# A change to a kernel

A Trainium2 kernel in raw Bass. Each change is traced through the code before it is run; then its result is given, and at the end why.

## The inputs

From the reference program:

~~~python
D_MODEL = 1024
BATCH = 1
SEQ = 512
DEPTH = 2
SB_HEAD_DIM = 64
SB_HEADS = D_MODEL // 128
SB_WIDTH = SB_HEADS * SB_HEAD_DIM
BLOCK_Q = 128
RET_HEADS = D_MODEL // 256
RET_QK_DIM = 128
RET_V_DIM = 2 * RET_QK_DIM
RET_QK_WIDTH = RET_HEADS * RET_QK_DIM
RET_V_WIDTH = RET_HEADS * RET_V_DIM
RET_CHUNK = 128
ROPE_BASE = 10000.0
SPLIT_SIZES = (SB_WIDTH, SB_WIDTH, SB_WIDTH,
               RET_QK_WIDTH, RET_QK_WIDTH, RET_V_WIDTH,
               RET_V_WIDTH,
               2 * D_MODEL)
IN_COLS = sum(SPLIT_SIZES)
SPLIT_POINTS = tuple(int(v) for v in np.cumsum(SPLIT_SIZES)[:-1])
D_FF = ((8 * D_MODEL // 3 + 127) // 128) * 128
CONV_WIDTH = 3
EPS = 1e-6
kernel_name = "hybrid_stickbreaking_retention_convffn"
_drawn_inputs = setup_inputs
def setup_inputs(seed: int = 0) -> dict:
    key = jax.random.key(seed)
    ks = jax.random.split(key, 16)
    f32 = jnp.float32
    def dense(k, shape, fan_in):
        return jax.random.normal(k, shape, f32) * fan_in ** -0.5
    def gain(k, shape):
        return 1.0 + 0.02 * jax.random.normal(k, shape, f32)
    return {
        "x": jax.random.normal(ks[0], (BATCH, SEQ, D_MODEL), f32),
        "attn_norm": gain(ks[1], (DEPTH, D_MODEL)),
        "w_in": dense(ks[2], (DEPTH, D_MODEL, IN_COLS), D_MODEL),
        "b_gate": 0.02 * jax.random.normal(ks[3], (DEPTH, 2 * D_MODEL), f32),
        "sb_w_out": dense(ks[4], (DEPTH, SB_WIDTH, D_MODEL), SB_WIDTH),
        "ret_norm": gain(ks[5], (DEPTH, RET_V_WIDTH)),
        "ret_w_out": dense(ks[6], (DEPTH, RET_V_WIDTH, D_MODEL), RET_V_WIDTH),
        "w_o": dense(ks[7], (DEPTH, D_MODEL, D_MODEL), D_MODEL),
        "ffn_norm": gain(ks[8], (DEPTH, D_MODEL)),
        "w_up": dense(ks[9], (DEPTH, D_MODEL, 2 * D_FF), D_MODEL),
        "conv_w": dense(ks[10], (DEPTH, CONV_WIDTH, D_FF), CONV_WIDTH),
        "conv_b": 0.02 * jax.random.normal(ks[11], (DEPTH, D_FF), f32),
        "w_down": dense(ks[12], (DEPTH, D_FF, D_MODEL), D_FF),
        "final_norm": gain(ks[13], (D_MODEL,)),
    }
def setup_inputs(seed=0):
    import zlib
    import numpy as np
    out = dict(_drawn_inputs(seed))
    spreads = {}
    factors = {'b_gate': 8.0, 'ret_norm': 5.769, 'ffn_norm': 2.809, 'conv_b': 3.518, 'final_norm': 2.749}
    for name, (base, spread) in spreads.items():
        noise = np.random.default_rng([zlib.crc32(name.encode()), seed]).standard_normal(out[name].shape)
        drawn = base * np.exp(spread * noise) if base else spread * noise
        out[name] = __import__('jax').numpy.asarray(drawn.astype(out[name].dtype))
    for name, factor in factors.items():
        out[name] = (out[name] * factor).astype(out[name].dtype)
    return out
~~~

## The kernel

This version passes the check below. Parts that the changes do not touch are left out, as marked.

~~~python
from contextlib import ExitStack
import concourse.bass as bass
from concourse import mybir
ALU = mybir.AluOpType
ACT = mybir.ActivationFunctionType
F32 = mybir.dt.float32
F32R = mybir.dt.float32r
BF16 = mybir.dt.bfloat16
P = 128
S = 512
D = 1024
DEPTH = 2
KT = D // P
TT = S // P
SB_HEADS = 8
SB_PAIRS = SB_HEADS // 2
RET_HEADS = 4
FT = 22
EPS = 1e-6
RING = 4
SLAB = 1024
AHEAD = 3
V_SLABS = 12
IN_UNITS = 20
# ... lines 25 to 29 left out
SLABS = DOWN0 + FT
SLOT_USES = [(SLABS - s + RING - 1) // RING for s in range(RING)]
WO_TILE = 2 * (IN_UNITS + 8)
UP_TILE = WO_TILE + 8
DOWN_TILE = UP_TILE + 2 * FT
TILES = DOWN_TILE + 8
TILE_CREDIT = 8
SLOT_CREDIT = RING
PAR_ATTN, PAR_FFN, PAR_RET, PAR_BG, PAR_CONV = 0, 8, 16, 24, 40
NPAR = PAR_CONV + 4 * FT
BLK = {0: 0, 1: 512, 3: 896, 2: 1024}
WIDTH = {c: S - P * c for c in range(TT)}
ECOLS = 1280
DECS = 2 * S + RET_HEADS
CHUNK_DECAY = [(1.0 - 2.0 ** (-5 - r)) ** P for r in range(RET_HEADS)]
QK_AT = {17 + 3 * h if h else 16: h for h in range(SB_HEADS)}
TURN_AT = {19 + 3 * h: h for h in range(SB_HEADS)}
PV_AT = {20 + 3 * h: h for h in range(SB_HEADS)}
RA_AT = {42 + 3 * r: r for r in range(RET_HEADS)}
RB_AT = {43 + 3 * r: r for r in range(RET_HEADS)}
RC_AT = {44 + 3 * r: r for r in range(RET_HEADS)}
RT_AT = {45 + 3 * r if r < RET_HEADS - 1 else 55: r for r in range(RET_HEADS)}
NORM1_AT = 3
GR_TILE, GATE_TILE = 16, 24
SILU_AT = 42
SIGMOID_AT = {46: range(0, 10), 51: range(10, 16)}
DVE_OUT = 6
EARLY = 2
HALF = SLAB // 2
WARM_UP = 8
def unit_at(i):
    if V_SLABS <= i < YA0 and (i - V_SLABS) % 2 == 1:
        j = (i - V_SLABS) // 2
        for kind, first, n in (("qk", 0, 4), ("rot", 4, 4), ("gr", 8, 4), ("gate", 12, 8)):
# ... lines 64 to 72 left out
def trunk(nc, xt, wts, par, consts, rope, decay, out):
    with ExitStack() as ctx:
        def sem(name):
            return ctx.enter_context(nc.semaphore(name))
        at = [(nc.sbuf_base + 31) // 32 * 32]
        def sb(name, shape, dt, where=None):
            n = 1
            for s in shape[1:]:
                n *= s
            size = n * {BF16: 2, mybir.dt.uint8: 1}.get(dt, 4)
            if where is None:
                where = at[0]
                at[0] += (size + 31) // 32 * 32
            return nc.alloc_sbuf_tensor_at(name, shape, dt, offset=where)
        K = 1024
        x = sb("x", [P, KT, S], F32)
        u_hi = sb("u_hi", [P, KT, S], F32R)
        u_lo = sb("u_lo", [P, KT, S], F32R)
        w_hi = sb("w_hi", [P, RING, SLAB], F32R)
        ring_at = at[0]
        w_raw = sb("w_raw", [P, RING, SLAB], F32)
        w_lo = sb("w_lo", [P, RING, SLAB], F32R, ring_at)
        rinv = sb("rinv", [P, S], F32)
        pars = sb("pars", [P, DEPTH * NPAR + KT], F32)
        cst = sb("cst", [P, 3, P], F32)
        idf, onesf, halff = cst[:, 0, :], cst[:, 1, :], cst[:, 2, 0:TT]
        epsw = cst[:, 2, TT:2 * TT]
        epsf = cst[:, 2, TT:TT + 1]
        mark = sb("mark", [P, ECOLS], mybir.dt.uint8)
        live = sb("live", [P, P], BF16)
        rcol = sb("rcol", [P, TT], F32)
# ... lines 104 to 106 left out
        rstd = sb("rstd", [P, 2, TT], F32)
        M = at[0]
        QK, VS, RQK, VR_, SG_, G_ = M, M + 16 * K, M + 32 * K, M + 48 * K, M + 64 * K, M + 80 * K
        TMP = M + 112 * K
        q2 = sb("q2", [P, SB_HEADS, S], F32R, QK)
        k2 = sb("k2", [P, SB_HEADS, S], F32R, G_)
        q_lo = sb("q_lo", [P, SB_PAIRS, S], F32R, G_ + 22 * K)
        qk_tmp = sb("qk_tmp", [P, 2, S], F32, SG_ + 8 * K)
        osb = sb("osb", [P, SB_PAIRS, 2, S], F32R, QK)
        otmp = sb("otmp", [P, S], F32, G_ + 30 * K)
        v2 = sb("v2", [P, TT, SB_HEADS, 2, 64], F32R, VS)
        dec = sb("dec", [P, DECS], F32, VS)
        fade = dec[:, 0:S].rearrange("p (r t) -> p r t", r=RET_HEADS)
# ... lines 120 to 131 left out
        gate = sb("gate", [P, 2 * KT, S], F32, G_)
# ... lines 133 to 139 left out
        g_hi = sb("g_hi", [P, FT, S], F32R, M)
        g_lo = sb("g_lo", [P, FT, S], F32R, M + 44 * K)
        ca = sb("ca", [P, 2, S + 8], F32, M + 88 * K)
        cb_at = M + 88 * K + 8 * (S + 8)
        cb = sb("cb", [P, 2, S], F32, cb_at)
        cc = sb("cc", [P, 2, S], F32, cb_at + 4 * K)
        warm = sb("warm", [P, 512], BF16, TMP + 5 * K)
        sq = sb("sq", [P, S], F32, TMP)
        ssum = sb("ssum", [P, S], F32, TMP + 2 * K)
        assert TMP + 9 * K <= nc.sbuf_usable_end, (TMP + 9 * K, nc.sbuf_usable_end)
        ps = ctx.enter_context(nc.psum_tensor("ps", [P, 8, 512], F32))
        psf = ps[:, :, :].rearrange("p b n -> p (b n)")
        E0 = 4 * 512
# ... lines 153 to 168 left out
        s_tile = sem("s_tile")
        s_vt = sem("s_vt")
        s_sq = sem("s_sq")
        s_nrm = sem("s_nrm")
        s_rt = sem("s_rt")
        s_r = sem("s_r")
        s_uh = sem("s_uh")
        s_ul = sem("s_ul")
        s_cs = sem("s_cs")
        s_csr = sem("s_csr")
        s_rot = sem("s_rot")
        s_qh = sem("s_qh")
        s_qd = [sem(f"s_qd{g}") for g in range(2)]
        s_ql = sem("s_ql")
        s_vl = sem("s_vl")
        s_ah = sem("s_ah")
        s_al = sem("s_al")
        s_qk = sem("s_qk")
        s_keep = sem("s_keep")
        s_beta = sem("s_beta")
        s_live = sem("s_live")
# ... lines 190 to 220 left out
        s_cv = sem("s_cv")
        s_c2 = sem("s_c2")
        s_gf = sem("s_gf")
        s_gh = sem("s_gh")
        s_gl = sem("s_gl")
        s_fsq = sem("s_fsq")
        s_gx = sem("s_gx")
        s_fin = sem("s_fin")
        s_finp = sem("s_finp")
        s_out = sem("s_out")
        s_outp = sem("s_outp")
        def pcol(l, c):
            return pars[:, bass.ds(l * NPAR + c, 1)]
        block = ctx.enter_context(nc.Block())
        @block.sync
        def _(sp):
            def load(l, slot, i):
                sp.dma_start(w_raw[:, slot, :], wts[bass.ds(l * SLABS + i, 1), :, :]
                             .rearrange("a p n -> (a p) n")).then_inc(s_land[slot], 16)
            def load_x(k):
                sp.dma_start(x[:, k, :], xt[:, k, :]).then_inc(s_x[k], 16)
            load_x(0)
            sp.dma_start(w_raw[:, 0, 0:HALF], wts[0, :, 0:HALF]).then_inc(s_head, 16)
            load_x(1)
            sp.dma_start(w_raw[:, 0, HALF:SLAB], wts[0, :, HALF:SLAB]).then_inc(s_land[0], 16)
            for i in range(1, RING):
                load(0, i, i)
                load_x(2 * i)
                load_x(2 * i + 1)
            for l in range(DEPTH):
                for i, need in enumerate((3, 4, 1, 2)):
                    if l > 0:
                        sp.wait_ge(s_free, l * SLABS + need)
                        load(l, i, i)
                with sp.Fori(1, SLABS // RING) as r:
                    for j in range(RING):
                        sp.wait_ge(s_free, l * SLABS + r * RING + j + 1)
                        load(l, j, r * RING + j)
                for i in range(SLABS // RING * RING, SLABS):
                    sp.wait_ge(s_free, l * SLABS + i + 1)
                    load(l, i % RING, i)
            for k in range(DVE_OUT):
                sp.wait_ge(s_fin, k + 1)
                sp.dma_start(out[k], gate[:, k, :]).then_inc(s_out, 16)
            sp.wait_ge(s_out, 16 * DVE_OUT)
        @block.gpsimd
        def _(pool):
            def sum_squares(count, tile_of, tiles=KT):
                for k in range(tiles):
                    pool.wait_ge(s_x[k], 16)
                    pool.wait_ge(s_tile, tile_of(k))
                    dst = ssum if k == 0 else sq
                    if k > 0:
                        pool.wait_ge(s_sq, count + 2 * k - 1)
                    nc.gpsimd.tensor_tensor(dst[:], x[:, k, :], x[:, k, :], ALU.mult).then_inc(s_sq, 1)
                    if k > 0:
                        pool.wait_ge(s_sq, count + 2 * k)
                        nc.gpsimd.tensor_tensor(ssum[:], ssum[:], sq[:], ALU.add).then_inc(s_sq, 1)
            pool.wait_ge(s_x[3], 16)
            pool.dma_start(cst[:], consts[:, 0:3, :]).then_inc(s_cst, 16)
            pool.dma_start(gate[:, 0, 0:2 * P].rearrange("p (a b) -> p a b", a=2), consts[:, 3:5, :]).then_inc(s_cst, 16)
            for k in range(1, KT):
                pool.wait_ge(s_first, k + 1)
                if k > 1:
                    pool.wait_ge(s_sq, k - 1)
                nc.gpsimd.tensor_tensor(ssum[:], gate[:, KT, :] if k == 1 else ssum[:], gate[:, KT + k, :],
                                        ALU.add).then_inc(s_sq, 1 if k < KT - 1 else 9)
            pool.wait_ge(s_cst, 32)
            nc.gpsimd.tensor_copy(live[:], gate[:, 0, P:2 * P]).then_inc(s_cc, 1)
            nc.gpsimd.memset(mark[:], 0).then_inc(s_cc, 1)
            pool.wait_ge(s_cc, 2)
            for c in range(TT):
                nc.gpsimd.tensor_copy(mark[:, BLK[c] + WIDTH[c] - P:BLK[c] + WIDTH[c]], gate[:, 0, 0:P]).then_inc(s_cc, 1)
            for l in range(DEPTH):
                if l > 0:
                    sum_squares(l * 30, lambda k: l * TILES + k + 1)
                for h in range(SB_HEADS):
                    pool.wait_ge(s_beta, l * 8 + h + 1)
                    for c in range(TT):
                        o = BLK[c] + WIDTH[c]
                        nc.gpsimd.tensor_tensor(beta[:, o - P:o], beta[:, o - P:o], live[:], ALU.mult).then_inc(s_live, 1)
                for r in range(RET_HEADS):
                    n = 4 * 2 * r + 8
                    pool.wait_ge(s_bn, l * 32 + n)
                    nc.gpsimd.tensor_tensor(rstd[:, 0, :], mv[:, :, 1], epsw, ALU.add).then_inc(s_rs, 1)
                    pool.wait_ge(s_rs, l * 8 + 2 * r + 1)
                    nc.gpsimd.tensor_tensor(rstd[:, 1, :], rstd[:, 0, :], halff, ALU.pow).then_inc(s_rs, 1)
                sum_squares(l * 30 + 15, lambda k: l * TILES + TILE_CREDIT + WO_TILE + k + 1)
            sum_squares(DEPTH * 30, lambda k: DEPTH * TILES + k + 1, 4)
            for k in (4, 5):
                pool.wait_ge(s_fsq, k - 3)
                pool.wait_ge(s_sq, DEPTH * 30 + 3 + k)
                nc.gpsimd.tensor_tensor(ssum[:], ssum[:], gate[:, KT + k, :], ALU.add).then_inc(s_sq, 1)
            pool.wait_ge(s_gx, KT - DVE_OUT)
            pool.wait_ge(s_r, DEPTH * 3 + 1)
            for k in range(DVE_OUT, KT):
                nc.gpsimd.tensor_tensor(gate[:, k, :], gate[:, k, :], rinv[:], ALU.mult).then_inc(s_finp, 1)
            for k in range(DVE_OUT, KT):
                pool.wait_ge(s_finp, k - DVE_OUT + 1)
                pool.dma_start(out[k], gate[:, k, :]).then_inc(s_outp, 16)
            pool.wait_ge(s_outp, 16 * (KT - DVE_OUT))
        @block.scalar
        def _(act):
            def split_hi(l, i, g=0):
                s = i % RING
                act.wait_ge(s_land[s], l * (16 * SLOT_USES[s]) + g * 16 + 16 * (i // RING + 1))
                nc.scalar.activation(w_hi[:, s, :], w_raw[:, s, :], ACT.Copy).then_inc(s_hi, 1)
            def slab_done(l, i, g=0):
                act.wait_ge(s_free, l * SLABS + g * 4 + (i + 1 + SLOT_CREDIT))
            def root(l, n):
                act.wait_ge(s_cst, 32)
                act.wait_ge(s_nrm, l * 3 + n + 1)
                if n == 0:
                    nc.scalar.activation(rcol[:], ps[:, 2, 0:TT], ACT.Sqrt, bias=epsf, scale=1.0 / D).then_inc(s_rt, 1)
                else:
                    nc.scalar.activation(rinv[:], ps[:, 3 if n == 1 else 4, :], ACT.Sqrt, bias=epsf,
                                         scale=1.0 / D).then_inc(s_rt, 1)
            act.dma_start(pars[:], par).then_inc(s_par, 16)
            act.wait_ge(s_warm, 1)
            nc.scalar.activation(rcol[:, 0:1], warm[:, 0:1], ACT.Sqrt)
            def u_high(k, gain):
                nc.scalar.activation(u_hi[:, k, :], x[:, k, :], ACT.Copy, scale=gain).then_inc(s_uh, 1)
            def o_high(l, h):
                b, p = 64 * (h % 2), h // 2
                act.wait_ge(s_os, l * 8 + h + 1)
                nc.scalar.activation(osb[b:b + 64, p, 0, :], otmp[b:b + 64, :], ACT.Copy).then_inc(s_oh, 1)
            def square(k):
                nc.scalar.activation(gate[:, KT + k, :], x[:, k, :], ACT.Square).then_inc(s_first, 1)
            act.wait_ge(s_head, 16)
            nc.scalar.activation(w_hi[:, 0, 0:HALF], w_raw[:, 0, 0:HALF], ACT.Copy).then_inc(s_head_hi, 1)
# ... lines 351 to 356 left out
            for l in range(DEPTH):
# ... lines 358 to 376 left out
                for i in range(UP0):
# ... lines 378 to 454 left out
                    if i in SIGMOID_AT:
                        for k in SIGMOID_AT[i]:
                            act.wait_ge(s_tile, l * TILES + TILE_CREDIT + GATE_TILE + k + 1)
                            nc.scalar.activation(gate[:, k, :], gate[:, k, :], ACT.Sigmoid,
                                                 bias=pcol(l, PAR_BG + k)).then_inc(s_gate, 1)
                root(l, 2)
                with act.Fori(0, FT // 2) as g:
                    for j in range(4):
                        split_hi(l, UP0 + j + AHEAD, g)
                        if j % 2 == 1:
                            h = j // 2
                            n = UP_TILE + 2 * h
                            act.wait_ge(s_tile, l * TILES + g * 4 + (TILE_CREDIT + n + 1))
                            f = g * 2 + h
                            nc.scalar.activation(cc[:, h, :], ca[:, h, 2:2 + S], ACT.Identity,
                                                 scale=pars[:, bass.ds(l * NPAR + g * 8 + (PAR_CONV + 4 * h + 2), 1)],
                                                 bias=pars[:, bass.ds(l * NPAR + g * 8 + (PAR_CONV + 4 * h + 3), 1)]).then_inc(s_c1, 1)
                            act.wait_ge(s_cv, l * (2 * FT) + g * 4 + (2 * h + 2))
                            nc.scalar.activation(cc[:, h, :], cc[:, h, :], ACT.Silu).then_inc(s_c2, 1)
                            act.wait_ge(s_gf, l * FT + g * 2 + (h + 1))
                            nc.scalar.activation(g_hi[:, bass.ds(f, 1), :], cb[:, h:h + 1, :], ACT.Copy).then_inc(s_gh, 1)
                for i in range(DOWN0, SLABS):
                    if i + AHEAD < SLABS:
                        split_hi(l, i + AHEAD)
                    if i == DOWN0 + 10 and l + 1 < DEPTH:
                        for k in range(EARLY):
                            act.wait_ge(s_tile, l * TILES + TILE_CREDIT + DOWN_TILE + k + 1)
                            u_high(k, pcol(l + 1, PAR_ATTN + k))
            for k in range(4, KT):
                act.wait_ge(s_tile, DEPTH * TILES + k + 1)
                nc.scalar.activation(gate[:, KT + k, :], x[:, k, :], ACT.Square).then_inc(s_fsq, 1)
            act.wait_ge(s_nrm, DEPTH * 3 + 1)
            nc.scalar.activation(rinv[:], ps[:, 4, :], ACT.Sqrt, bias=epsf, scale=1.0 / D).then_inc(s_rt, 1)
        @block.vector
        def _(dve):
            def split_lo(l, i, g=0):
                s = i % RING
                dve.wait_ge(s_hi, l * SLABS + g * 4 + (i + 1))
                nc.vector.tensor_tensor(w_lo[:, s, :], w_raw[:, s, :], w_hi[:, s, :].bitcast(F32), ALU.subtract).then_inc(s_lo, 1)
            def slab_done(l, i, g=0):
                dve.wait_ge(s_free, l * SLABS + g * 4 + (i + 1 + SLOT_CREDIT))
            def u_low(count, k, gain):
                dve.wait_ge(s_uh, count + k + 1)
                nc.vector.scalar_tensor_tensor(out=u_lo[:, k, :], in0=x[:, k, :], scalar=gain, in1=u_hi[:, k, :].bitcast(F32),
                                               op0=ALU.mult, op1=ALU.subtract).then_inc(s_ul, 1)
            def o_low(l, h):
                b, p = 64 * (h % 2), h // 2
                dve.wait_ge(s_oh, l * 8 + h + 1)
                nc.vector.tensor_tensor(osb[b:b + 64, p, 1, :], otmp[b:b + 64, :], osb[b:b + 64, p, 0, :].bitcast(F32),
                                        ALU.subtract).then_inc(s_ol, 1)
            def last_tile(l):
                dve.wait_ge(s_free, l * SLABS + SLOT_CREDIT)
                nc.vector.tensor_tensor(x[:, KT - 1, :], x[:, KT - 1, :], ps[:, 3, :], ALU.add).then_inc(s_tile, 1)
            nc.vector.memset(warm[:], 0.0).then_inc(s_warm, 1)
            nc.vector.sem_inc(s_tile, TILE_CREDIT)
            nc.vector.sem_inc(s_ol, 1)
            nc.vector.sem_inc(s_of, 1)
# ... lines 512 to 515 left out
            gain0 = pars[:, PAR_ATTN:PAR_ATTN + 1]
            nc.vector.tensor_scalar(u_hi[:, 0, :], x[:, 0, :], gain0, None, ALU.mult).then_inc(s_u0, 1)
            dve.wait_ge(s_u0, 1)
            u_low(0, 0, gain0)
# ... lines 520 to 527 left out
            for l in range(DEPTH):
# ... lines 529 to 543 left out
                for i in range(UP0):
# ... lines 545 to 615 left out
                    if u:
# ... lines 617 to 621 left out
                        for t in range(2):
# ... lines 623 to 631 left out
                            if kind == "rot":
# ... lines 633 to 638 left out
                                nc.vector.tensor_tensor(rtmp[0:64, t, :], ps[64:128, 2 * (n % 2) + t, :], cs[64:128, 1, :],
                                                        ALU.mult).then_inc(s_rot, 1)
                                nc.vector.tensor_tensor(rtmp[64:128, t, :], ps[0:64, 2 * (n % 2) + t, :], cs[0:64, 1, :],
                                                        ALU.mult).then_inc(s_tile, 1)
                                dve.wait_ge(s_rot, step + 2)
                                dve.wait_ge(s_tile, l * TILES + TILE_CREDIT + 2 * n + t + 1)
                                nc.vector.tensor_tensor(qk_r[:, h, which, :], qk_r[:, h, which, :], rtmp[:, t, :], ALU.add).then_inc(s_rot, 1)
                            if kind in ("gr", "gate"):
                                dst = sg if kind == "gr" else gate
                                nc.vector.tensor_tensor(dst[:, k, :], src, rinv[:], ALU.mult).then_inc(s_tile, 1)
                            if kind == "ya":
                                dve.wait_ge(s_gate, l * 16 + k + 1)
                                nc.vector.tensor_tensor(gate[:, k, :], gate[:, k, :], src, ALU.mult).then_inc(s_tile, 1)
                            if kind == "yb":
                                dve.wait_ge(s_gate, l * 16 + 8 + k + 1)
                                nc.vector.tensor_tensor(gate[:, 8 + k, :], gate[:, 8 + k, :], src, ALU.mult).then_inc(s_tile, 1)
                                dve.wait_ge(s_tile, l * TILES + TILE_CREDIT + 2 * n + t + 1)
                                nc.vector.tensor_tensor(gate[:, k, :], gate[:, k, :], gate[:, 8 + k, :], ALU.add).then_inc(s_m, 1)
                            if kind == "wo":
                                if i == UP0 - 1 and t == 1:
                                    slab_done(l, i)
                                nc.vector.tensor_tensor(x[:, k, :], x[:, k, :], src, ALU.add).then_inc(s_tile, 1)
                        if kind == "qk":
                            for t in range(2):
                                p = 2 * (j // 2) + t
                                for b in (0, 64):
                                    h = 2 * p + b // 64
                                    hi = (q2, k2)[j % 2][b:b + 64, h, :]
                                    lo = q_lo[b:b + 64, p, :] if j % 2 == 0 else k2[64 - b:128 - b, h, :]
                                    dve.wait_ge(s_qh, l * 16 + 4 * j + 2 * t + b // 64 + 1)
                                    nc.vector.tensor_tensor(lo, qk_tmp[b:b + 64, t, :], hi.bitcast(F32), ALU.subtract).then_inc(s_ql, 1)
                        if kind == "yb":
                            for t in range(2):
                                k = 2 * j + t
                                dve.wait_ge(s_mh, l * 8 + k + 1)
# ... lines 674 to 679 left out
                    if i in QK_AT:
# ... lines 681 to 684 left out
                        nc.vector.tensor_tensor_scan(att[:, ::-1], att[:, ::-1], mark[:, ::-1], 1.0,
                                                     ALU.mult, ALU.max).then_inc(s_scan, 1)
                        dve.wait_ge(s_live, l * 32 + 4 * h + 4)
                        dve.wait_ge(s_scan, l * 8 + h + 1)
                        nc.vector.tensor_tensor(beta[:, 0:ECOLS - 1], beta[:, 0:ECOLS - 1], att[:, 1:ECOLS],
                                                ALU.mult).then_inc(s_a, 1)
                        if h > 0:
                            o_low(l, h - 1)
                nc.vector.memset(ca[:, :, 0:2], 0.0).then_inc(s_zero, 1)
                dve.wait_ge(s_zero, l + 1)
                dve.wait_ge(s_rt, l * 3 + 3)
                nc.vector.reciprocal(rinv[:], rinv[:]).then_inc(s_r, 1)
                with dve.Fori(0, FT // 2) as g:
                    for j in range(4):
                        split_lo(l, UP0 + j + AHEAD, g)
                        if j % 2 == 1:
# ... lines 701 to 703 left out
                            dve.wait_ge(s_r, l * 3 + 3)
                            nc.vector.tensor_tensor(ca[:, h, 2:2 + S], ps[:, 2 * h, :], rinv[:], ALU.mult).then_inc(s_tile, 1)
                            dve.wait_ge(s_gl, l * FT + g * 2 + (h + 1))
                            nc.vector.tensor_tensor(cb[:, h, :], ps[:, 2 * h + 1, :], rinv[:], ALU.mult).then_inc(s_tile, 1)
                            dve.wait_ge(s_c1, l * FT + g * 2 + (h + 1))
                            nc.vector.scalar_tensor_tensor(out=cc[:, h, :], in0=ca[:, h, 1:1 + S], scalar=cw[1], in1=cc[:, h, :],
                                                           op0=ALU.mult, op1=ALU.add).then_inc(s_cv, 1)
                            dve.wait_ge(s_cv, l * (2 * FT) + g * 4 + (2 * h + 1))
                            nc.vector.scalar_tensor_tensor(out=cc[:, h, :], in0=ca[:, h, 0:S], scalar=cw[0], in1=cc[:, h, :],
                                                           op0=ALU.mult, op1=ALU.add).then_inc(s_cv, 1)
                            dve.wait_ge(s_c2, l * FT + g * 2 + (h + 1))
                            dve.wait_ge(s_tile, l * TILES + g * 4 + (TILE_CREDIT + UP_TILE + 2 * h + 2))
                            nc.vector.tensor_tensor(cb[:, h, :], cc[:, h, :], cb[:, h, :], ALU.mult).then_inc(s_gf, 1)
                            dve.wait_ge(s_gh, l * FT + g * 2 + (h + 1))
                            nc.vector.tensor_tensor(g_lo[:, bass.ds(g * 2 + h, 1), :], cb[:, h:h + 1, :],
                                                    g_hi[:, bass.ds(g * 2 + h, 1), :].bitcast(F32), ALU.subtract).then_inc(s_gl, 1)
                for i in range(DOWN0, SLABS):
                    if i + AHEAD < SLABS:
                        split_lo(l, i + AHEAD)
                    if i in (DOWN0 + 10, SLABS - 1):
                        q = (i - DOWN0) // 11
                        for t in range(4 if q == 0 else 3):
                            if q == 1:
                                dve.wait_ge(s_part, l * 4 + 2 + t)
                            else:
                                slab_done(l, i)
                            nc.vector.tensor_tensor(x[:, 4 * q + t, :], x[:, 4 * q + t, :], ps[:, 4 - 4 * q + t, :],
                                                    ALU.add).then_inc(s_tile, 1)
                        if q == 0 and l + 1 < DEPTH:
                            for t in range(EARLY):
                                u_low(l * 16 + 16, t, pcol(l + 1, PAR_ATTN + t))
            last_tile(DEPTH)
            for k in range(DVE_OUT, KT):
                dve.wait_ge(s_tile, DEPTH * TILES + k + 1)
                nc.vector.tensor_scalar(gate[:, k, :], x[:, k, :], pars[:, DEPTH * NPAR + k:DEPTH * NPAR + k + 1], None,
                                        ALU.mult).then_inc(s_gx, 1)
            dve.wait_ge(s_rt, DEPTH * 3 + 1)
            nc.vector.reciprocal(rinv[:], rinv[:]).then_inc(s_r, 1)
            dve.wait_ge(s_r, DEPTH * 3 + 1)
            for k in range(DVE_OUT):
                nc.vector.scalar_tensor_tensor(out=gate[:, k, :], in0=x[:, k, :], scalar=pars[:, DEPTH * NPAR + k:DEPTH * NPAR + k + 1],
                                               in1=rinv[:], op0=ALU.mult, op1=ALU.mult).then_inc(s_fin, 1)
        @block.tensor
        def _(pe):
            def slab_ready(l, i, g=0):
                pe.wait_ge(s_lo, l * SLABS + g * 4 + (i + 1))
            def three(dst, a_hi, a_lo, b_hi, b_lo, start, stop):
                nc.tensor.matmul(dst, a_hi, b_hi, start=start, stop=False)
                nc.tensor.matmul(dst, a_hi, b_lo, start=False, stop=False)
                return nc.tensor.matmul(dst, a_lo, b_hi, start=False, stop=stop)
            def unit_tail(slot, r_hi, r_lo, k0, pair):
                for t in range(2):
                    for kk in range(4):
                        c = kk * 256 + t * P
                        mm = three(ps[:, 2 * pair + t, :], w_hi[:, slot, c:c + P], w_lo[:, slot, c:c + P],
                                   r_hi[:, k0 + kk, :], r_lo[:, k0 + kk, :], False, kk == 3)
                    mm.then_inc(s_part if t == 0 else s_free, 1)
            def unit_slab(slot, r_hi, r_lo, k0, first, last, pair, before_k=None, before_tile=None):
                for kk in range(4):
                    if before_k:
                        before_k(k0 + kk)
                    for t in range(2):
                        if kk == 0 and first:
                            before_tile(t)
                        c = kk * 256 + t * P
                        mm = three(ps[:, 2 * pair + t, :], w_hi[:, slot, c:c + P], w_lo[:, slot, c:c + P],
                                   r_hi[:, k0 + kk, :], r_lo[:, k0 + kk, :], first and kk == 0, last and kk == 3)
                mm.then_inc(s_free, 1)
            def v_slab(slot, k0, first, last, quad, before_k, before_tile):
                for kk in range(2):
                    before_k(k0 + kk)
                    for tt in range(TT):
                        if kk == 0 and first:
                            before_tile(tt)
                        c = kk * 512
                        mm = three(ps[:, 4 * quad + tt, :], u_hi[:, k0 + kk, tt * P:(tt + 1) * P], u_lo[:, k0 + kk, tt * P:(tt + 1) * P],
                                   w_hi[:, slot, c:c + 512], w_lo[:, slot, c:c + 512], first and kk == 0, last and kk == 1)
                mm.then_inc(s_free, 1)
# ... lines 782 to 791 left out
                pe.wait_ge(s_ul, 2)
                for tt in range(TT):
                    mm = three(ps[:, 4 + tt, :], u_hi[:, 1, tt * P:(tt + 1) * P], u_lo[:, 1, tt * P:(tt + 1) * P],
                               w_hi[:, 0, HALF:SLAB], w_lo[:, 0, HALF:SLAB], False, False)
                mm.then_inc(s_free, 1)
            def scores(l, h):
                b, p = 64 * (h % 2), h // 2
                pe.wait_ge(s_ql, l * 16 + (6, 8, 14, 16)[p])
                pe.wait_ge(s_qd[p // 2], l * 32 + 32)
                if h == 0:
                    pe.wait_ge(s_vt, l * 12 + 12)
                for c in (0, 1, 3, 2):
                    t = TT - 1 - c
                    nc.tensor.matmul(psf[:, E0 + BLK[c]:E0 + BLK[c] + WIDTH[c]], q2[:, h, t * P:(t + 1) * P],
                                     k2[:, h, 0:WIDTH[c]], start=(c != 3), stop=False, skip_group_check=True)
                for c in (0, 1, 3, 2):
                    t = TT - 1 - c
                    mm = nc.tensor.matmul(psf[:, E0 + BLK[c]:E0 + BLK[c] + WIDTH[c]], q_lo[b:b + 64, p, t * P:(t + 1) * P],
                                          k2[b:b + 64, h, 0:WIDTH[c]], start=False, stop=(c != 1), skip_group_check=True)
                mm.then_inc(s_qk, 1)
            def turn(l, h):
                pe.wait_ge(s_a, l * 8 + h + 1)
                for c in (0, 1, 3, 2):
                    for t in range(c, TT):
                        o = E0 + BLK[c] + (t - c) * P
                        a = BLK[TT - 1 - t] + c * P
                        mm = nc.tensor.transpose(psf[:, o:o + P], beta[:, a:a + P], idf)
                mm.then_inc(s_turn, 1)
            def weigh(l, h):
                pe.wait_ge(s_al, l * 8 + h + 1)
                if h > 0:
                    pe.wait_ge(s_os, l * 8 + h)
                pe.wait_ge(s_vt, l * 12 + 12)
                for c in range(TT):
                    for n, a_part in enumerate((sp_hi, sp_lo)):
                        mm = nc.tensor.matmul(ps[:, 7, c * P:S], v2[:, c, h, :, :],
                                              a_part[:, BLK[c]:BLK[c] + WIDTH[c]], start=(c == 0 and n == 0),
                                              stop=(c == TT - 1 and n == 1), skip_group_check=True)
                mm.then_inc(s_pv, 1)
            def ret_scores(l, r):
                for c in range(TT - 1):
                    mm = nc.tensor.transpose(ps[:, 5, c * P:(c + 1) * P], qk_r[:, r, 1, c * P:(c + 1) * P], idf)
                mm.then_inc(s_kt, 1)
                for c in range(TT):
                    mm = nc.tensor.matmul(ps[:, 4, c * P:(c + 1) * P], qk_r[:, r, 1, c * P:(c + 1) * P],
                                          qk_r[:, r, 0, c * P:(c + 1) * P], start=True, stop=True)
                mm.then_inc(s_s, 1)
            def ret_inner(l, r):
                pe.wait_ge(s_sd, l * 4 + r + 1)
                pe.wait_ge(s_ktc, l * 4 + r + 1)
                for c in range(TT - 1):
                    mm = nc.tensor.matmul(ps[:, 5, c * 256:c * 256 + 256] if c < 2 else ps[:, 4, 0:256], k_t[:, c, :],
                                          v_r[:, r, c, :], start=True, stop=True)
                mm.then_inc(s_kv, 1)
                for j in range(TT):
                    nc.tensor.matmul(ps[:, 6 + j // 2, (j % 2) * 256:(j % 2) * 256 + 256], att[:, j * P:(j + 1) * P],
                                     v_r[:, r, j, :], start=(j % 2 == 0), stop=(j == 0), skip_group_check=True)
            def ret_cross(l, r):
                pe.wait_ge(s_qx, l * 4 + r + 1)
                pe.wait_ge(s_st, l * 8 + 2 * r + 2)
                for j in range(1, TT):
                    mm = nc.tensor.matmul(ps[:, 6 + j // 2, (j % 2) * 256:(j % 2) * 256 + 256], q_x[:, j - 1, :],
                                          state[:, j - 1, :], start=False, stop=True, skip_group_check=True)
                mm.then_inc(s_o, 1)
# ... lines 856 to 860 left out
            for l in range(DEPTH):
# ... lines 862 to 868 left out
                        def operand(k):
                            if g == 0:
                                pe.wait_ge(s_ul, l * 16 + k + 1)
                        def bank_free(tt):
                            if g == 0:
                                pe.wait_ge(s_tile, l * TILES + tt + 1)
                            elif g == 1:
                                pe.wait_ge(s_tile, l * TILES + 4 + tt + 1)
                                if tt == 2:
                                    pe.wait_ge(s_rt, l * 3 + 1)
                                if tt == 3:
                                    pe.wait_ge(s_rt, l * 3 + 2)
                            else:
                                pe.wait_ge(s_vl, l * 4 + tt + 1)
# ... lines 883 to 885 left out
                        def bank_free(t):
                            if j < 2:
                                pe.wait_ge(s_vt, l * 12 + 4 + 2 * j + t + 1)
                            else:
                                pe.wait_ge(s_tile, l * TILES + TILE_CREDIT + 2 * (j - 2) + t + 1)
# ... lines 891 to 899 left out
                        def bank_free(t):
                            pe.wait_ge(s_tile, l * TILES + TILE_CREDIT + 2 * (n - 2) + t + 1)
                        def operand(k):
                            if i < YB0:
                                pe.wait_ge(s_ol, l * 8 + 8 + 1)
                            elif i < WO0:
                                pe.wait_ge(s_orl, l * 8 + k + 1)
                            else:
                                pe.wait_ge(s_ml, l * 8 + k + 1)
# ... lines 909 to 947 left out
                def up_units(g, first):
                    for j in range(4):
                        slab_ready(l, UP0 + j, g)
                        h = j // 2
                        def bank_free(t):
                            pe.wait_ge(s_tile, l * TILES + g * 4 + (TILE_CREDIT + UP_TILE + 2 * (h - 2) + t + 1))
                        def operand(k):
                            if first:
                                pe.wait_ge(s_ul, l * 16 + 8 + k + 1)
                        unit_slab((UP0 + j) % RING, u_hi, u_lo, 4 * (j % 2), j % 2 == 0, j % 2 == 1, h, operand, bank_free)
                        if first and j == 0:
                            pe.wait_ge(s_sq, l * 30 + 30)
                            nc.tensor.matmul(ps[:, 4, :], onesf, ssum[:], start=True, stop=True).then_inc(s_nrm, 1)
                up_units(0, True)
                with pe.Fori(1, FT // 2) as g:
                    up_units(g, False)
                for i in range(DOWN0, SLABS):
# ... lines 965 to 975 left out
                    for kk in range(2):
# ... lines 977 to 979 left out
                        for t in range(4):
                            if q == 1 and f == 0:
                                pe.wait_ge(s_tile, l * TILES + TILE_CREDIT + DOWN_TILE - 4 + t + 1)
                            c = kk * 512 + t * P
                            mm = three(ps[:, 4 - 4 * q + t, :], w_hi[:, slot, c:c + P], w_lo[:, slot, c:c + P],
                                       g_hi[:, f, :], g_lo[:, f, :], f == 0, f == FT - 1)
                    mm.then_inc(s_free, 1)
            pe.wait_ge(s_sq, DEPTH * 30 + 9)
            nc.tensor.matmul(ps[:, 4, :], onesf, ssum[:], start=True, stop=False)
            for k in range(6, KT):
                pe.wait_ge(s_fsq, k - 3)
                mm = nc.tensor.matmul(ps[:, 4, :], onesf, gate[:, KT + k, :], start=False, stop=(k == KT - 1))
            mm.then_inc(s_nrm, 1)
def kernel(x, attn_norm, w_in, b_gate, sb_w_out, ret_norm, ret_w_out, w_o,
           ffn_norm, w_up, conv_w, conv_b, w_down, final_norm):
    import numpy as np
    import concourse.bacc as bacc
    from concourse.bass_utils import run_bass_kernel_spmd as run
    f32 = np.float32
    def unit_slabs(w):
        k, n = w.shape
        return w.reshape(k // 512, 4, P, n // 256, 256).transpose(3, 0, 2, 1, 4).reshape(-1, P, SLAB)
    def group_slabs(w):
        k, n = w.shape
        return w.reshape(k // 256, 2, P, n // 512, 512).transpose(3, 0, 2, 1, 4).reshape(-1, P, SLAB)
    def cols(v):
        return np.asarray(v).reshape(-1, P).T
    slabs, pars = [], []
# ... lines 1008 to 1036 left out
    scale = 128.0 ** -0.5
# ... lines 1038 to 1045 left out
        "consts": consts,
        "rope": rope,
        "decay": decay.astype(f32),
    }
    nc = bacc.Bacc("TRN2", target_bir_lowering=False, num_devices=1)
    aps = [nc.dram_tensor(n, a.shape, mybir.dt.from_np(a.dtype), kind="ExternalInput").ap() for n, a in arrays.items()]
    out = nc.dram_tensor("out", (KT, P, S), F32, kind="ExternalOutput").ap()
    trunk(nc, *aps, out)
    r = run(nc, [arrays], core_ids=[0])
    y = r.results[0]["out"]
    return np.ascontiguousarray(y.reshape(D, S).T).reshape(1, S, D)
~~~

## The check

Each version is built for the chip and then run in the instruction-level simulator with its race detector on. The run must end, and the outputs must be finite and agree with the reference within bounds. A version can fail by a data race, a semaphore race, a deadlock, NaN or inf, wrong values, a read of memory that it has not written, or a refusal by the build. The simulator fills memory that was never written with NaN and refuses most reads of bytes that still belong to an earlier tile.

## Change 1, to the kernel above

~~~diff
--- before.py
+++ after.py
@@ -53,7 +53,7 @@
 GR_TILE, GATE_TILE = 16, 24
 SILU_AT = 42
 SIGMOID_AT = {46: range(0, 10), 51: range(10, 16)}
-DVE_OUT = 6
+PIECES = [(0, 0), (1, 0), (2, 0), (3, 0), (1, 1), (2, 1), (3, 1), (0, 1)]
 EARLY = 2
 HALF = SLAB // 2
 WARM_UP = 8
@@ -86,8 +86,12 @@
             return nc.alloc_sbuf_tensor_at(name, shape, dt, offset=where)
         K = 1024
         x = sb("x", [P, KT, S], F32)
+        u_hi_at = at[0]
         u_hi = sb("u_hi", [P, KT, S], F32R)
+        xg = sb("xg", [P, KT, S], F32, u_hi_at)
+        u_lo_at = at[0]
         u_lo = sb("u_lo", [P, KT, S], F32R)
+        rows = sb("rows", [P, TT, D], F32, u_lo_at)
         w_hi = sb("w_hi", [P, RING, SLAB], F32R)
         ring_at = at[0]
         w_raw = sb("w_raw", [P, RING, SLAB], F32)
@@ -110,7 +114,8 @@
         TMP = M + 112 * K
         q2 = sb("q2", [P, SB_HEADS, S], F32R, QK)
         k2 = sb("k2", [P, SB_HEADS, S], F32R, G_)
-        q_lo = sb("q_lo", [P, SB_PAIRS, S], F32R, G_ + 22 * K)
+        q_lo = [sb(f"q_lo{p}", [P, 2, S], F32R, (SG_ + 12 * K, TMP + 5 * K, G_ + 22 * K, G_ + 26 * K)[p])
+                for p in range(SB_PAIRS)]
         qk_tmp = sb("qk_tmp", [P, 2, S], F32, SG_ + 8 * K)
         osb = sb("osb", [P, SB_PAIRS, 2, S], F32R, QK)
         otmp = sb("otmp", [P, S], F32, G_ + 30 * K)
@@ -143,7 +148,7 @@
         cb_at = M + 88 * K + 8 * (S + 8)
         cb = sb("cb", [P, 2, S], F32, cb_at)
         cc = sb("cc", [P, 2, S], F32, cb_at + 4 * K)
-        warm = sb("warm", [P, 512], BF16, TMP + 5 * K)
+        warm = sb("warm", [P, 512], BF16, G_ + 8 * K)
         sq = sb("sq", [P, S], F32, TMP)
         ssum = sb("ssum", [P, S], F32, TMP + 2 * K)
         assert TMP + 9 * K <= nc.sbuf_usable_end, (TMP + 9 * K, nc.sbuf_usable_end)
@@ -180,6 +185,7 @@
         s_qh = sem("s_qh")
         s_qd = [sem(f"s_qd{g}") for g in range(2)]
         s_ql = sem("s_ql")
+        s_qz = sem("s_qz")
         s_vl = sem("s_vl")
         s_ah = sem("s_ah")
         s_al = sem("s_al")
@@ -224,11 +230,12 @@
         s_gh = sem("s_gh")
         s_gl = sem("s_gl")
         s_fsq = sem("s_fsq")
-        s_gx = sem("s_gx")
-        s_fin = sem("s_fin")
-        s_finp = sem("s_finp")
+        s_xga = sem("s_xga")
+        s_xgd = sem("s_xgd")
+        s_xt = sem("s_xt")
+        s_find = sem("s_find")
+        s_fina = sem("s_fina")
         s_out = sem("s_out")
-        s_outp = sem("s_outp")
         def pcol(l, c):
             return pars[:, bass.ds(l * NPAR + c, 1)]
         block = ctx.enter_context(nc.Block())
@@ -259,10 +266,13 @@
                 for i in range(SLABS // RING * RING, SLABS):
                     sp.wait_ge(s_free, l * SLABS + i + 1)
                     load(l, i % RING, i)
-            for k in range(DVE_OUT):
-                sp.wait_ge(s_fin, k + 1)
-                sp.dma_start(out[k], gate[:, k, :]).then_inc(s_out, 16)
-            sp.wait_ge(s_out, 16 * DVE_OUT)
+            for n, (tt, h) in enumerate(PIECES):
+                if n % 2 == 0:
+                    sp.wait_ge(s_find, n // 2 + 1)
+                else:
+                    sp.wait_ge(s_fina, n // 2 + 1)
+                sp.dma_start(out[tt, :, h * 512:h * 512 + 512], rows[:, tt, h * 512:h * 512 + 512]).then_inc(s_out, 16)
+            sp.wait_ge(s_out, 16 * len(PIECES))
         @block.gpsimd
         def _(pool):
             def sum_squares(count, tile_of, tiles=KT):
@@ -294,6 +304,8 @@
             for l in range(DEPTH):
                 if l > 0:
                     sum_squares(l * 30, lambda k: l * TILES + k + 1)
+                for p in range(SB_PAIRS):
+                    nc.gpsimd.memset(q_lo[p][:].bitcast(F32), 0.0).then_inc(s_qz, 1)
                 for h in range(SB_HEADS):
                     pool.wait_ge(s_beta, l * 8 + h + 1)
                     for c in range(TT):
@@ -307,18 +319,10 @@
                     nc.gpsimd.tensor_tensor(rstd[:, 1, :], rstd[:, 0, :], halff, ALU.pow).then_inc(s_rs, 1)
                 sum_squares(l * 30 + 15, lambda k: l * TILES + TILE_CREDIT + WO_TILE + k + 1)
             sum_squares(DEPTH * 30, lambda k: DEPTH * TILES + k + 1, 4)
-            for k in (4, 5):
+            for k in (4, 5, 6):
                 pool.wait_ge(s_fsq, k - 3)
                 pool.wait_ge(s_sq, DEPTH * 30 + 3 + k)
                 nc.gpsimd.tensor_tensor(ssum[:], ssum[:], gate[:, KT + k, :], ALU.add).then_inc(s_sq, 1)
-            pool.wait_ge(s_gx, KT - DVE_OUT)
-            pool.wait_ge(s_r, DEPTH * 3 + 1)
-            for k in range(DVE_OUT, KT):
-                nc.gpsimd.tensor_tensor(gate[:, k, :], gate[:, k, :], rinv[:], ALU.mult).then_inc(s_finp, 1)
-            for k in range(DVE_OUT, KT):
-                pool.wait_ge(s_finp, k - DVE_OUT + 1)
-                pool.dma_start(out[k], gate[:, k, :]).then_inc(s_outp, 16)
-            pool.wait_ge(s_outp, 16 * (KT - DVE_OUT))
         @block.scalar
         def _(act):
             def split_hi(l, i, g=0):
@@ -480,11 +484,22 @@
                         for k in range(EARLY):
                             act.wait_ge(s_tile, l * TILES + TILE_CREDIT + DOWN_TILE + k + 1)
                             u_high(k, pcol(l + 1, PAR_ATTN + k))
+            nc.scalar.activation(rcol[:, 0:1], epsf, ACT.Sqrt)
+            for k in range(4):
+                act.wait_ge(s_tile, DEPTH * TILES + k + 1)
+                nc.scalar.activation(xg[:, k, :], x[:, k, :], ACT.Copy,
+                                     scale=pars[:, DEPTH * NPAR + k:DEPTH * NPAR + k + 1]).then_inc(s_xga, 1)
             for k in range(4, KT):
                 act.wait_ge(s_tile, DEPTH * TILES + k + 1)
                 nc.scalar.activation(gate[:, KT + k, :], x[:, k, :], ACT.Square).then_inc(s_fsq, 1)
             act.wait_ge(s_nrm, DEPTH * 3 + 1)
-            nc.scalar.activation(rinv[:], ps[:, 4, :], ACT.Sqrt, bias=epsf, scale=1.0 / D).then_inc(s_rt, 1)
+            nc.scalar.activation(rcol[:], ps[:, 0, 0:TT], ACT.Sqrt, bias=epsf, scale=1.0 / D).then_inc(s_rt, 1)
+            act.wait_ge(s_r, DEPTH * 3 + 1)
+            for n, (tt, h) in enumerate(PIECES):
+                if n % 2 == 1:
+                    act.wait_ge(s_xt, n + 1)
+                    nc.scalar.activation(rows[:, tt, h * 512:h * 512 + 512], ps[:, tt + 4 - 4 * h, :], ACT.Copy,
+                                         scale=rcol[:, tt:tt + 1]).then_inc(s_fina, 1)
         @block.vector
         def _(dve):
             def split_lo(l, i, g=0):
@@ -502,6 +517,10 @@
                 dve.wait_ge(s_oh, l * 8 + h + 1)
                 nc.vector.tensor_tensor(osb[b:b + 64, p, 1, :], otmp[b:b + 64, :], osb[b:b + 64, p, 0, :].bitcast(F32),
                                         ALU.subtract).then_inc(s_ol, 1)
+            def gained(k):
+                dve.wait_ge(s_tile, DEPTH * TILES + k + 1)
+                nc.vector.tensor_scalar(xg[:, k, :], x[:, k, :], pars[:, DEPTH * NPAR + k:DEPTH * NPAR + k + 1], None,
+                                        ALU.mult).then_inc(s_xgd, 1)
             def last_tile(l):
                 dve.wait_ge(s_free, l * SLABS + SLOT_CREDIT)
                 nc.vector.tensor_tensor(x[:, KT - 1, :], x[:, KT - 1, :], ps[:, 3, :], ALU.add).then_inc(s_tile, 1)
@@ -664,7 +683,9 @@
                                 for b in (0, 64):
                                     h = 2 * p + b // 64
                                     hi = (q2, k2)[j % 2][b:b + 64, h, :]
-                                    lo = q_lo[b:b + 64, p, :] if j % 2 == 0 else k2[64 - b:128 - b, h, :]
+                                    lo = q_lo[p][b:b + 64, b // 64, :] if j % 2 == 0 else k2[64 - b:128 - b, h, :]
+                                    if j % 2 == 0:
+                                        dve.wait_ge(s_qz, l * SB_PAIRS + p + 1)
                                     dve.wait_ge(s_qh, l * 16 + 4 * j + 2 * t + b // 64 + 1)
                                     nc.vector.tensor_tensor(lo, qk_tmp[b:b + 64, t, :], hi.bitcast(F32), ALU.subtract).then_inc(s_ql, 1)
                         if kind == "yb":
@@ -729,20 +750,21 @@
                                 slab_done(l, i)
                             nc.vector.tensor_tensor(x[:, 4 * q + t, :], x[:, 4 * q + t, :], ps[:, 4 - 4 * q + t, :],
                                                     ALU.add).then_inc(s_tile, 1)
+                            if q == 1 and l + 1 == DEPTH:
+                                gained(4 + t)
                         if q == 0 and l + 1 < DEPTH:
                             for t in range(EARLY):
                                 u_low(l * 16 + 16, t, pcol(l + 1, PAR_ATTN + t))
             last_tile(DEPTH)
-            for k in range(DVE_OUT, KT):
-                dve.wait_ge(s_tile, DEPTH * TILES + k + 1)
-                nc.vector.tensor_scalar(gate[:, k, :], x[:, k, :], pars[:, DEPTH * NPAR + k:DEPTH * NPAR + k + 1], None,
-                                        ALU.mult).then_inc(s_gx, 1)
+            gained(KT - 1)
             dve.wait_ge(s_rt, DEPTH * 3 + 1)
-            nc.vector.reciprocal(rinv[:], rinv[:]).then_inc(s_r, 1)
+            nc.vector.reciprocal(rcol[:], rcol[:]).then_inc(s_r, 1)
             dve.wait_ge(s_r, DEPTH * 3 + 1)
-            for k in range(DVE_OUT):
-                nc.vector.scalar_tensor_tensor(out=gate[:, k, :], in0=x[:, k, :], scalar=pars[:, DEPTH * NPAR + k:DEPTH * NPAR + k + 1],
-                                               in1=rinv[:], op0=ALU.mult, op1=ALU.mult).then_inc(s_fin, 1)
+            for n, (tt, h) in enumerate(PIECES):
+                if n % 2 == 0:
+                    dve.wait_ge(s_xt, n + 1)
+                    nc.vector.tensor_scalar(rows[:, tt, h * 512:h * 512 + 512], ps[:, tt + 4 - 4 * h, :], rcol[:, tt:tt + 1], None,
+                                            ALU.mult).then_inc(s_find, 1)
         @block.tensor
         def _(pe):
             def slab_ready(l, i, g=0):
@@ -795,7 +817,7 @@
                                w_hi[:, 0, HALF:SLAB], w_lo[:, 0, HALF:SLAB], False, False)
                 mm.then_inc(s_free, 1)
             def scores(l, h):
-                b, p = 64 * (h % 2), h // 2
+                p = h // 2
                 pe.wait_ge(s_ql, l * 16 + (6, 8, 14, 16)[p])
                 pe.wait_ge(s_qd[p // 2], l * 32 + 32)
                 if h == 0:
@@ -806,8 +828,8 @@
                                      k2[:, h, 0:WIDTH[c]], start=(c != 3), stop=False, skip_group_check=True)
                 for c in (0, 1, 3, 2):
                     t = TT - 1 - c
-                    mm = nc.tensor.matmul(psf[:, E0 + BLK[c]:E0 + BLK[c] + WIDTH[c]], q_lo[b:b + 64, p, t * P:(t + 1) * P],
-                                          k2[b:b + 64, h, 0:WIDTH[c]], start=False, stop=(c != 1), skip_group_check=True)
+                    mm = nc.tensor.matmul(psf[:, E0 + BLK[c]:E0 + BLK[c] + WIDTH[c]], q_lo[p][:, h % 2, t * P:(t + 1) * P],
+                                          k2[:, h, 0:WIDTH[c]], start=False, stop=(c != 1), skip_group_check=True)
                 mm.then_inc(s_qk, 1)
             def turn(l, h):
                 pe.wait_ge(s_a, l * 8 + h + 1)
@@ -984,12 +1006,29 @@
                             mm = three(ps[:, 4 - 4 * q + t, :], w_hi[:, slot, c:c + P], w_lo[:, slot, c:c + P],
                                        g_hi[:, f, :], g_lo[:, f, :], f == 0, f == FT - 1)
                     mm.then_inc(s_free, 1)
-            pe.wait_ge(s_sq, DEPTH * 30 + 9)
-            nc.tensor.matmul(ps[:, 4, :], onesf, ssum[:], start=True, stop=False)
-            for k in range(6, KT):
-                pe.wait_ge(s_fsq, k - 3)
-                mm = nc.tensor.matmul(ps[:, 4, :], onesf, gate[:, KT + k, :], start=False, stop=(k == KT - 1))
+            def turn_rows(tt, h):
+                for k in range(4):
+                    mm = nc.tensor.transpose(ps[:, tt + 4 - 4 * h, k * P:(k + 1) * P], xg[:, 4 * h + k, tt * P:(tt + 1) * P], idf)
+                mm.then_inc(s_xt, 1)
+            pe.wait_ge(s_xga, 4)
+            for tt, h in PIECES[:3]:
+                turn_rows(tt, h)
+            pe.wait_ge(s_tile, DEPTH * TILES + 5)
+            pe.wait_ge(s_sq, DEPTH * 30 + 10)
+            for tt in range(TT):
+                nc.tensor.matmul(ps[:, 0, tt:tt + 1], ssum[:, tt * P:(tt + 1) * P], onesf[:, 0:1],
+                                 start=(tt == 0), stop=False, skip_group_check=True)
+            pe.wait_ge(s_fsq, 4)
+            for tt in range(TT):
+                mm = nc.tensor.matmul(ps[:, 0, tt:tt + 1], gate[:, 2 * KT - 1, tt * P:(tt + 1) * P], onesf[:, 0:1],
+                                      start=False, stop=(tt == TT - 1), skip_group_check=True)
             mm.then_inc(s_nrm, 1)
+            turn_rows(*PIECES[3])
+            pe.wait_ge(s_xgd, 4)
+            for tt, h in PIECES[4:7]:
+                turn_rows(tt, h)
+            pe.wait_ge(s_rt, DEPTH * 3 + 1)
+            turn_rows(*PIECES[7])
 def kernel(x, attn_norm, w_in, b_gate, sb_w_out, ret_norm, ret_w_out, w_o,
            ffn_norm, w_up, conv_w, conv_b, w_down, final_norm):
     import numpy as np
@@ -1049,8 +1088,8 @@
     }
     nc = bacc.Bacc("TRN2", target_bir_lowering=False, num_devices=1)
     aps = [nc.dram_tensor(n, a.shape, mybir.dt.from_np(a.dtype), kind="ExternalInput").ap() for n, a in arrays.items()]
-    out = nc.dram_tensor("out", (KT, P, S), F32, kind="ExternalOutput").ap()
+    out = nc.dram_tensor("out", (TT, P, D), F32, kind="ExternalOutput").ap()
     trunk(nc, *aps, out)
     r = run(nc, [arrays], core_ids=[0])
     y = r.results[0]["out"]
-    return np.ascontiguousarray(y.reshape(D, S).T).reshape(1, S, D)
+    return np.ascontiguousarray(y).reshape(1, S, D)
~~~

### Trace

1. The hunks, in order.
 - `DVE_OUT` gives way to `PIECES`, eight (token tile, half) pairs.
 - `xg` aliases `u_hi` and `rows` aliases `u_lo`, 16 KiB each.
 - `q_lo` becomes four 4 KiB tiles at SG_+12K, TMP+5K, G_+22K and G_+26K; `warm` moves to G_+8K.
 - Semaphores: `s_qz`, `s_xga`, `s_xgd`, `s_xt`, `s_find`, `s_fina` are new; `s_gx`, `s_fin`, `s_finp`, `s_outp` go.
 - SP stores eight pieces of `rows`.
 - Pool clears `q_lo` in each layer, adds square 6 to `ssum`, and loses its final multiply and stores.
 - ACT does a dummy Sqrt, `xg` 0..3, a Sqrt into `rcol` from bank 0, and the odd pieces.
 - DVE does `gained` 4..7, a reciprocal of `rcol`, and the even pieces; the `q_lo` writes change.
 - PE reads 128 rows in the second score pass; the tail is rewritten with `turn_rows`.
 - `out` becomes (TT, P, D).

2. Score values. For h=0, `q_lo[0][0:64, 0, :]` holds the low part and rows 64:128 of that plane hold zeros. For h=1, rows 64:128 of plane 1 hold it and 0:64 are zero. The moving operand is `k2[:, h, :]`, whose other half is the low part of k (`k2[64 - b:128 - b, h, :]`). Zero times a finite value adds nothing, so the product equals the old 64-row one. Is all of `k2[:, h]` written by then? The first pass already reads all 128 rows, behind `s_ql` at 6: four increments from j=0 plus two from j=1. The second pass reads the same bytes.

3. The clears. `nc.gpsimd.memset(q_lo[p][:].bitcast(F32), 0.0)` increments `s_qz`: 1..4 in layer 0, 5..8 in layer 1. DVE waits `l * SB_PAIRS + p + 1`, so 1 and 2 at j=0 and 3 and 4 at j=2, then 5..8. The low part lands after its clear, and PE sees both through `s_ql`. In layer 0 the Pool reaches the clears after the constant copies and before any `s_beta` wait, so no cycle forms. SBUF is a legal Pool memset target. The F32 view feeds a F32R matmul; zero bits are the same in both. Whether the builder objects to the producer's dtype is not stated by the Trainium skill; this stays a small residue.

4. Who else holds those bytes in layer 0? G_+22K..30K is gate tiles 11..14. ACT squares write tiles 8..15 at the start and Pool adds consume them. Tile 14 is read by the k=6 add, and the k=7 add waits `s_sq` 6. Tile 15 lies outside `q_lo`. The clears therefore follow those reads.

5. In layer 1, SG_+12K is M+76K, inside `g_lo` (M+44K..88K), planes 16 and 17. Can the clear precede PE's down matmuls? `sum_squares` runs first and its k=7 wait is `s_tile >= TILES + 8`; that last increment is `last_tile`, which waits `s_free` at SLABS + 4. All down slabs have finished. `ca`, `cb`, `cc` end near M+100.1K, below G_+22K = M+102K.

6. Later users of the slots. Units sit at odd i from 13: qk 13..19, rot 21..27, gr 29..35, gate 37..51. `q_lo[0]` is read at i=16 and 20; sg tiles 6 and 7 (SG_+12K) are written at i=35. `qk_tmp` ends at SG_+12K exactly. `q_lo[1]` is read at 23 and 26. The printed names near it are `sq` and `ssum`, ending at TMP+4K. Some views are left out, so TMP+5K..9K cannot be checked fully. `q_lo[2]` and `q_lo[3]` keep the old bytes, and gate tile 11 comes at i=47.

7. `warm` at G_+8K is 1 KiB of `k2` head 4. DVE memsets it, then ACT reads it after `s_warm`. Head 4 of k comes with qk j=3 at i=19, behind matmuls that PE finishes after the warm-up ones (the PSUM page of the Trainium skill says matmuls start and complete in program order). Moving it also removes a clash with the `q_lo[1]` clear. This closes.

8. `xg`. ACT waits `s_tile >= 2*TILES + k + 1` for k=0..3. Layer 1's down tiles start at TILES + 8 + DOWN_TILE = 2*TILES, so the numbers match. PE's up units, the last readers of `u_hi`, precede the down matmuls feeding these tiles. `gained(4 + t)` for t=0..2 waits 2*TILES+5..7, met by the add just before; `gained(7)` follows `last_tile(DEPTH)`. Scale by a pars column in a Copy is the form `u_high` uses. Four `s_xga` and four `s_xgd` increments meet both PE waits.

9. Sum of squares. Starting at 60, tiles 0..3 give 7, so 67. The adds for k=4, 5, 6 wait 67, 68, 69 and end at 70. PE waits `DEPTH * 30 + 10` = 70. Square 7 is left, and PE takes it from `gate[:, 2 * KT - 1, :]` (tile 15) after `s_fsq` 4. No square is lost.

10. PSUM on the tail. Pieces 0..2 use banks 4, 5, 6, whose tile adds lie behind `s_xga` 4. The norm goes to bank 0 after 2*TILES+5, when tile 4 has been read. Does `start` only on tt=0 suffice? The PSUM page of the Trainium skill says that flag clears the bits over the whole bank and quadrants; columns 1..3 then overwrite, and the second four matmuls accumulate. One [128, 1] column per token tile is the wanted layout.

11. Pieces continue: (3,0) to bank 7, read by tile 3's add long before; (1,1), (2,1), (3,1) to banks 1, 2, 3 after `s_xgd` 4, which follows the reads for tiles 5, 6, 7. Bank 0 is reused by (0,1) only after `s_rt >= 7`, the ACT Sqrt that read it. DVE reads banks 4, 6, 1, 3 and ACT 5, 7, 2, 0, each after `s_xt >= n + 1`; no bank has two engines at once.

12. Scale and waits. `s_nrm` reaches 7, ACT writes `rcol`, `s_rt` 7, DVE inverts in place, `s_r` 7; both engines wait that before using `rcol`. Could the dummy Sqrt damage `rcol` early? It comes after all of ACT's layer-1 work, and the real Sqrt overwrites all four columns. PE does not need a DVE or ACT piece before writing the next, so no cycle exists.

13. Output. Transposed block k of half h lands at column h*512 + k*128, dimension (4h+k)*128+p; rows are tokens of tile tt. `rows` is read by SP behind `s_find` or `s_fina` at n//2+1 (1..4). Eight DMAs reach 128, the only `s_out` wait. `np.ascontiguousarray(y).reshape(1, S, D)` needs no transpose. Dropping `s_gx`, `s_finp` and `s_outp` leaves no waiter behind.

14. Weighing. No printed line yields a fault. The riskiest new access is the layer-1 clear of `q_lo[0]` over `g_lo`, closed by the Pool's `s_tile` wait on tile 7. Residues are the unprinted tenants of TMP+5K..9K and SG_+12K, and the builder's view of an F32 memset feeding F32R. The forecast is a pass.

Verdict before the run: it passes the check (chance of passing: 80 in 100).

### Result

The version passed the check. It also gave the right result on a Trainium2 chip.

## Why change 1 passed

A near version failed with a data race:

~~~text
RaceCondition: Single-core race (core 0)
WRITE(q_lo1_70) without proper synchronization with prior op READ(warm_101) which is PE instruction #8, but this WRITE is only synchronized with PE instructions through #0.
Prior Instruction I-3415 :  PE Matmult out=[dt.float32@ps_set+3584:[[4096, 128], [1, 512]]] in=[dt.bfloat16@warm_101_set:[[512, 128], [1, 512]], dt.bfloat16@warm_101_set:[[512, 128], [1, 128]]] start_tensor_calc=True stop_tensor_calc=True tile_size=(128, 128) tile_position=(0, 0) 
Current Instruction I-271 :  PL Memset out=[dt.float32@q_lo1_70_set:[[1024, 128], [1, 1024]]] mode=Const constant=0  update:S[s_qz]++1
~~~

From that version to this one:

~~~diff
--- before.py
+++ after.py
@@ -149,5 +149,5 @@
         cb = sb("cb", [P, 2, S], F32, cb_at)
         cc = sb("cc", [P, 2, S], F32, cb_at + 4 * K)
-        warm = sb("warm", [P, 512], BF16, TMP + 5 * K)
+        warm = sb("warm", [P, 512], BF16, G_ + 8 * K)
         sq = sb("sq", [P, S], F32, TMP)
         ssum = sb("ssum", [P, S], F32, TMP + 2 * K)
~~~

The sharpest risk is `q_lo[1]`, new at `TMP + 5 * K`. Its layer-0 clear, `nc.gpsimd.memset(q_lo[p][:].bitcast(F32), 0.0)`, has no wait on PE; the Pool waits before it concern a load of `x`, squares, constants and its own adds and copies.

The near version kept `warm` at `TMP + 5 * K`. `warm` is 1 KiB and `q_lo[1]` 4 KiB, so the clear covered all of `warm`. The message names the pair: `WRITE(q_lo1_70)` by I-271 against `READ(warm_101)` by PE Matmult I-3415, ordered with PE only through #0 while the read is #8. The rule, from the message, is that a write must be synchronized with earlier readers of the same bytes on another engine.

The line that differs, `warm = sb("warm", [P, 512], BF16, G_ + 8 * K)`, puts `warm` in gate tile 4, which is also `k2` head 4. The Pool's early copies use gate tile 0 and its adds tiles 8 to 15; the `q_lo` tiles in that region start at `G_ + 22 * K`. Head 4 of `k2` is written only with unit j=3, at i=19, from PSUM results of later PE matmuls; the PSUM page says matmuls complete in program order. The unchanged kernel had `warm` at `TMP + 5 * K` too, but `q_lo` then lay at `G_ + 22 * K`.

The trace in hindsight. Step 7 decided it: moving `warm` "also removes a clash with the `q_lo[1]` clear", which is the pair the near version's message names. Step 14 nevertheless ranked the layer-1 clear of `q_lo[0]` as the riskiest access, with its own closing wait.

Step 7's place for the warm-up matmuls in PE order rests on left-out lines. Steps 3 and 6 left two doubts open: the F32 clear feeding F32R matmuls, and unprinted tenants at TMP+5K. The build and the race-checked run settle both for the checker, and the chip gave the right result.

To carry over. When a buffer is moved onto bytes used by a start-up scratch tile, look for a wait between the scratch tile's last reader, on whichever engine, and the new buffer's first write, including a clear that waits for nothing.
